# A change to a kernel

A Trainium2 kernel in raw Bass. Each change is traced through the code before it is run; then its result is given, and at the end why.

## The inputs

From the reference program:

~~~python
D_MODEL = 1024
BATCH = 1
SEQ = 256
DEPTH = 2
HEAD_DIM = 64
BRANCH_WIDTH = 512
N_BRANCH = 4
SSM_HEADS = 8
SSM_HEAD_DIM = 64
SSM_INNER = SSM_HEADS * SSM_HEAD_DIM
SSM_GROUPS = 2
SSM_STATE = 128
SSM_CONV = 4
SSM_CHUNK = 256
SSM_CONV_CH = SSM_INNER + 2 * SSM_GROUPS * SSM_STATE
FOX_HEADS = 8
MOBA_HEADS = 8
MOBA_BLOCK = 256
MOBA_TOPK = 3
MOBA_Q_BLOCK = 64
DSA_HEADS = 8
IDX_HEADS = 4
IDX_DIM = 64
DSA_TOPK = 256
Q_BLOCK = 128
ROPE_THETA = 10000.0
FFN_HIDDEN = -(-8 * D_MODEL // (3 * 256)) * 256
EPS = 1e-6
IN_SPLITS = (
    SSM_INNER, SSM_INNER, SSM_GROUPS * SSM_STATE, SSM_GROUPS * SSM_STATE, SSM_HEADS,
    FOX_HEADS * HEAD_DIM, FOX_HEADS * HEAD_DIM, FOX_HEADS * HEAD_DIM, FOX_HEADS,
    MOBA_HEADS * HEAD_DIM, MOBA_HEADS * HEAD_DIM, MOBA_HEADS * HEAD_DIM,
    DSA_HEADS * HEAD_DIM, DSA_HEADS * HEAD_DIM, DSA_HEADS * HEAD_DIM,
    IDX_HEADS * IDX_DIM, IDX_DIM, IDX_HEADS,
)
D_IN = sum(IN_SPLITS)
CTX_LEN = 256
GRID_W = 64
A_HEADS = 4
def setup_inputs(seed=0):
    out = dict(first_inputs(seed))
    for name, value in second_inputs(seed + 1).items():
        if name != "x":
            out[name + "_2"] = value
    return out
def setup_inputs(seed=0):
    import zlib
    import numpy as np
    out = dict(_drawn_inputs(seed))
    spreads = {}
    factors = {'b_gate': 4.639,
     'norm1_g_2': 3.804,
     'ln_v_g_2': 6.679,
     'ln_v_b_2': 8.0,
     'b_s_2': 8.0,
     'q_norm_g_2': 8.0,
     'k_norm_g_2': 8.0,
     'lam_q1_2': 3.173,
     'lam_k1_2': 197.168,
     'lam_q2_2': 6.094,
     'lam_k2_2': 189.168,
     'subln_g_2': 5.692,
     'conv_b_2': 8.0,
     'ln_c_g_2': 8.0,
     'ln_c_b_2': 37.693,
     'ffn_conv_b_2': 8.0,
     'norm2_g_2': 3.944}
    for name, (base, spread) in spreads.items():
        noise = np.random.default_rng([zlib.crc32(name.encode()), seed]).standard_normal(out[name].shape)
        drawn = base * np.exp(spread * noise) if base else spread * noise
        out[name] = jnp.asarray(drawn.astype(out[name].dtype))
    for name, factor in factors.items():
        out[name] = (out[name] * factor).astype(out[name].dtype)
    return out
~~~

## The kernel

This version passes the check below. Parts that the changes do not touch are left out, as marked.

~~~python
import math
from contextlib import ExitStack
import numpy as np
import concourse.bass as bass
from concourse import mybir
ALU = mybir.AluOpType
ACT = mybir.ActivationFunctionType
F32 = mybir.dt.float32
F32R = mybir.dt.float32r
AX_X = mybir.AxisListType.X
P = 128
D = 1024
KD = D // P
SEQ = 256
DEPTH = 2
EPS = 1e-6
NEG = -1e30
NW = 512
HD = 64
HEADS = 8
BW = HEADS * HD
C_Z, C_XBC, C_DT = 0, 512, 1536
C_FOX, C_FF = 1544, 3080
C_MOBA, C_DSA = 3088, 4624
C_IQ, C_IK, C_IW = 6160, 6416, 6480
D_IN = 6484
XBC = 1024
TAPS = 4
IDX_HEADS = 4
KEEP = 64
FFN = 2816
KF = FFN // P
BRANCHES = 4
A_W, B_W, C_W = 256, 512, 256
B_HEADS, B_V, B_QK = 4, 128, 64
C_Q, C_K, C_V, C_C = 512, 1024, 1536, 2048
IN_COLS = 2560
C_CONV = 31
PADC = C_CONV // 2
MODS = 6
RING_W, RING_S, AHEAD = 4, 4, 3
OPERAND_AT, OPERAND_STEP = 384, 512
SLAB_K = 2
FREE_BANKS = (4, 5, 6, 7)
def widths(n):
    return [(a, min(NW, n - a)) for a in range(0, n, NW)]
class Step:
    def __init__(self, kind, n=None, gain=None, x=None, sums0=None, out0=None, used=None, src=None, col=None,
                 waits=None, dst=None, kt=None, bank=None, hi=None, blocks=None, s=None, weight=None, layer=None, row=None,
                 w=None, act=None, tiles=None, banks=None, first=None, last=None, c=None, a=None, evac=None, turned=None,
                 ready=None, l=None, bank_t=None, xs=None, h=None, q=None, sums=None, ybanks=None, heads=None, g=None, br=None,
                 j=None, vcol=None, qt=None, mix=None, x0=None, f=None, war=None, silu=None, mc=None, gate=None, i=None,
                 k=None, lo=None, halves=None, sq0=None, ssq0=None, t=None, k0=None, sq=None, n0=None, pool=False, split=None,
                 d=None, after=()):
        self.kind = kind
        self.n, self.gain, self.x, self.sums0, self.out0, self.used, self.src, self.col, self.waits = n, gain, x, sums0, out0, used, src, col, waits
        self.dst, self.kt, self.bank, self.hi, self.blocks, self.s, self.weight, self.layer, self.row = dst, kt, bank, hi, blocks, s, weight, layer, row
        self.w, self.act, self.tiles, self.banks, self.first, self.last, self.c, self.a, self.evac = w, act, tiles, banks, first, last, c, a, evac
        self.turned, self.ready, self.l, self.bank_t, self.xs, self.h, self.q, self.sums, self.ybanks = turned, ready, l, bank_t, xs, h, q, sums, ybanks
        self.heads, self.g, self.br, self.j, self.vcol, self.qt, self.mix, self.x0, self.f = heads, g, br, j, vcol, qt, mix, x0, f
        self.war, self.silu, self.mc, self.gate, self.i, self.k, self.lo, self.halves, self.sq0 = war, silu, mc, gate, i, k, lo, halves, sq0
        self.ssq0, self.t, self.k0, self.sq, self.n0, self.pool, self.split, self.d = ssq0, t, k0, sq, n0, pool, split, d
        self.after = list(after)
class Planner:
    def __init__(self):
        self.steps = []
        self.uses = [0] * 8
        self.count = {}
        self.gemm_banks = 0
        self.turns = (0, 1, 2, 3)
        self.free = FREE_BANKS
        self.slabs = []
        self.first_slab, self.x_start = {}, {}
        self.dense = []
        self.mod_queue, self.mod_every, self.mod_since, self.mod_bank = [], 0, 0, 0
        self.mod_reads, self.mod_last = [], []
    def bank(self, b):
        k = self.uses[b]
        self.uses[b] += 1
        return (b, k)
    def misc(self):
        return self.bank(self.free[self.tick("free_turn") % len(self.free)])
    def gemm_bank(self):
        self.gemm_banks += 1
        return self.bank(self.turns[(self.gemm_banks - 1) % len(self.turns)])
    def gemm_turn(self):
        self.gemm_banks += 1
        return self.turns[(self.gemm_banks - 1) % len(self.turns)]
    def next_bank(self):
        return self.turns[self.gemm_banks % len(self.turns)]
    def tick(self, name, n=1):
        self.count[name] = self.count.get(name, 0) + n
        return self.count[name]
    def now(self, name):
        return self.count.get(name, 0)
    def add(self, kind, **k):
        st = Step(kind=kind, **k)
        self.steps.append(st)
        return st
def drained(*banks):
    return [(f"psum_free{b}", k + 1) for b, k in banks]
def interleave(a, b):
    out, i = [], 0
    for n, s in enumerate(a):
        out.append(s)
        while i < len(b) and (i + 1) * len(a) <= (n + 1) * len(b):
            out.append(b[i])
            i += 1
    return out + b[i:]
def weave(slabs, others):
    out, i = [], 0
    for at, st in others:
        while i < min(at, len(slabs)):
            out.append(slabs[i])
            i += 1
        out.append(st)
    return out + slabs[i:]
def gemm(pl, weight, layer, act, tiles, nk, col0, width, evac, row0=0, kt0=0, ready=(), turned=False, **more):
    steps = []
    hasdict = isinstance(ready, dict)
    for c, (a, w) in enumerate(widths(width)):
        banks = []
        for _ in range(w // P if turned else tiles):
            banks.append(pl.gemm_bank())
        for k in range(0, nk, SLAB_K):
            n = min(SLAB_K, nk - k)
            last = k + n == nk
            st = Step(kind="slab", s=len(pl.slabs), weight=weight, layer=layer, row=row0 + k, n=n, col=col0 + a, w=w,
                      act=act, kt=kt0 + k, tiles=tiles, banks=banks, first=k == 0, last=last, c=c, a=a, evac=evac,
                      turned=turned, **more)
            st.ready = []
            if c == 0 and hasdict:
                st.ready = [w for i in range(n) for w in ready.get(k + i, [])]
            elif c == 0 and k == 0:
                st.ready = list(ready)
            b, use = banks[-1]
            st.used = (f"psum_full{b}", use + 1) if last else ("slab_used", pl.tick("slab_used"))
            pl.slabs.append(st)
            st.d = len(pl.dense)
            pl.dense.append(st)
            steps.append(st)
            if pl.mod_every:
                pl.mod_since += 1
                if pl.mod_queue and pl.mod_since % pl.mod_every == 0:
                    st.after = mod_ride(pl, pl.mod_bank)
                elif pl.mod_since % pl.mod_every == pl.mod_gap:
                    st.after = mod_reader(pl, pl.mod_bank)
            elif (pl.mod_queue or pl.mod_last) and tiles == 2 and st.s >= 3 * RING_W:
                at, slabs_in = k // SLAB_K, -(-nk // SLAB_K)
                if pl.mod_queue and at % 4 == 0 and at + 3 < slabs_in:
                    st.after = mod_ride(pl, pl.next_bank())
                elif at % 4 == 2:
                    st.after = mod_reader(pl, pl.next_bank())
    return steps
MOD_COLS = list(range(0, 2 * KD)) + list(range(3 * KD, 5 * KD))
MOD_GATES = (list(range(2 * KD, 3 * KD)), list(range(5 * KD, 6 * KD)))
def mod_ride(pl, bank):
    l, c = pl.mod_queue.pop(0)
    n = len(pl.mod_reads) + len(pl.mod_last)
    st = Step(kind="slab", s=len(pl.slabs), weight="w_mod_2", layer=l, c=c, evac="mod", mc=n, banks=[pl.bank(bank)],
              first=True, last=True, war=pl.mod_reads[n - 2] if n >= 2 else [])
    b, use = st.banks[0]
    st.used = (f"psum_full{b}", use + 1)
    pl.slabs.append(st)
    pl.mod_last.append(st)
    return [st]
def mod_reader(pl, bank):
    if not pl.mod_last:
        return []
    st = pl.mod_last.pop(0)
    l, c, part = st.layer, st.c, st.c // KD
    bk = pl.bank(bank)
    pl.mod_reads.append([(f"psum_full{bk[0]}", bk[1] + 1)])
    if part in (2, 5):
        return [Step(kind="mod_gate", l=l, c=c, mc=st.mc, gate=part // 3, j=c % KD, waits=drained(*st.banks), banks=[bk])]
    steps = [Step(kind="mod_cols", l=l, c=c, mc=st.mc, waits=drained(*st.banks), banks=[bk])]
    if part in (1, 4) and c % KD == KD - 1:
        steps.append(Step(kind="mod_gain", l=l, i=part // 3, waits=drained(bk)))
    return steps
def plan_first(pl):
    pl.mod_queue = [(i, c) for i in range(DEPTH) for c in MOD_COLS]
    for l in range(DEPTH):
        def split(src, col, waits, dst, kt, blocks=2):
            bk = pl.misc()
            return Step(kind="split", src=src, col=col, waits=list(waits), dst=dst, kt=kt, bank=bk,
                        hi=pl.tick("split_hi"), blocks=blocks)
        def split_ready(ss):
            return {s.kt + i: drained(s.bank) for s in ss for i in range(s.blocks)}
        def norm(g):
            n = pl.tick("norms")
            x0 = pl.now("x_new")
            ss = [split("x", 256 * i, [("x_new", x0 - 2 + 2 * (i // 2))], "act", 2 * i) for i in range(4)]
            for st in ss:
                st.gain = g
            pl.steps += ss
            pl.add("norm", n=n, x=x0)
            return n, split_ready(ss)
        def postnorm(g, out):
            n = pl.now("postnorms")
            pl.tick("postnorms")
            for st in out:
                st.g = n
            st = pl.add("postnorm", n=n, gain=g, x0=pl.now("x_new"), mix=drained(*out[-1].banks))
            pl.tick("x_new", 4)
        nm, ready = norm(2 * l)
        u = gemm(pl, "w_in", l, "act", 2, KD, 0, D_IN, "u", ready=ready, i=nm)
        per = KD // SLAB_K
        merged = {}
        def u_upto(col):
            return drained(*u[((col - 1) // NW) * per].banks)
        def branch_splits(n, waits):
            return [split("y", 256 * g, waits, "y%d" % (n % 2), 2 * g) for g in range(2)]
        conv = Step(kind="conv", l=l, banks=[pl.bank(b) for b in FREE_BANKS], waits=u_upto(C_DT))
        decay = dict(l=l, waits=u_upto(C_FF + HEADS), bank=pl.bank(4), bank_t=pl.bank(5))
        cb = Step(kind="cb", l=l, banks=[pl.bank(6), pl.bank(7)], xs=[pl.bank(4), pl.bank(5)])
        ssm = [(14, conv)] + [(14 + k, Step(kind="conv_tap", l=l, k=k)) for k in range(1, TAPS)]
        ssm += [(14 + TAPS, Step(kind="conv_silu", l=l)), (30, Step(kind="decay", **decay)), (35, Step(kind="decay_sum", **decay)),
               (36, Step(kind="decay_turn", **decay)), (37, cb)]
        if l == 0:
            ssm.append((10, Step(kind="cond")))
        ybanks = [pl.bank(6), pl.bank(7)]
        for h in range(HEADS + 1):
            at = 38 + (3 * h + 1) // 2
            if h:
                head = dict(l=l, h=h - 1, q=l * HEADS + h - 1, ybanks=ybanks)
                ssm.append((at + (1 if h < HEADS else 0), Step(kind="ssm_m", **head)))
                ssm.append((min(at + 2, 38 + (3 * HEADS + 1) // 2), Step(kind="ssm_b", **head)))
            if h < HEADS:
                ssm.append((at, Step(kind="ssm_a", l=l, h=h, q=l * HEADS + h, bank=pl.bank(4 + h % 2),
                                     sums=drained(decay["bank_t"]))))
        ssm.sort(key=lambda v: v[0])
        ssm.append((len(u) - 1, Step(kind="ssm_y", l=l, ybanks=ybanks)))
        ssm_splits = branch_splits(0, [("ssm_out", 4 * (l + 1))])
        def attention(br, qcol, waits):
            banks = [pl.bank(b) for b in FREE_BANKS]
            steps = [Step(kind="qkT", l=l, br=br, col=qcol, banks=banks, waits=waits)]
            base = pl.now("heads")
            pl.tick("heads", HEADS)
            for i in range(HEADS + 3):
                for kind, h in (("attn_s", i), ("attn_v", i - 3), ("attn_t", i - 2), ("attn_e", i)):
                    if 0 <= h < HEADS:
                        q = base + h
                        steps.append(Step(kind=kind, l=l, br=br, h=h, q=q, vcol=qcol + 2 * BW + h * HD,
                                          bank=None if kind == "attn_e" else pl.bank(4 + q % 2 + (0 if kind == "attn_s" else 2)),
                                          waits=drained(*banks) if kind == "attn_s" else
                                          u_upto(qcol + 3 * BW) if kind == "attn_v" else []))
            return steps, [("attn_bank", steps[-1].bank)]
        def head_out(steps):
            return drained(*[s.bank for s in steps if s.kind == "attn_v"][-2:])
        def gates(n, j):
            g = pl.now("gates")
            pl.tick("gates")
            return gemm(pl, "w_gate", l, "act", 2, KD, n * D + j * NW, NW, "gate", g=g, br=n, j=j, i=nm,
                        war=[("merged", merged.get(g - 2, 0))])
        def proj(n, j, ready):
            g = base_gate + 2 * n + j
            ps = gemm(pl, "w_branch", l, "y%d" % (n % 2), 2, BW // P, j * NW, NW, "proj", row0=n * (BW // P),
                      ready=ready, g=g, br=n, j=j)
            if n:
                merged[g] = pl.tick("merged", 2)
            return ps
# ... lines 262 to 273 left out
        for t in range(2):
            more = dict(l=l, qt=t, banks=rels[t], waits=drained(*ids), q=2 * l + t)
            idx.append(Step(kind="idx", **more))
            (keep if t else idx).append(Step(kind="idx_sum", **more))
            keep += [Step(kind="idx_top", l=l, qt=t, k=k) for k in range(0, KEEP // 8, 2)]
            keep.append(Step(kind="idx_mask", l=l, qt=t))
        moba, _ = attention("moba", C_MOBA, roped[:1])
        beside = []
        for st in moba:
            beside += [st] + ([keep.pop(0)] if st.kind == "attn_v" and keep else [])
        moba_splits = branch_splits(2, head_out(moba))
        dsa, _ = attention("dsa", C_DSA, roped[1:2])
        dsa_splits = branch_splits(3, head_out(dsa))
        y = [drained(*[s.bank for s in ss]) for ss in (ssm_splits, fox_splits, moba_splits, dsa_splits)]
        g = gates(0, 0)
        pl.steps += g[:2] + ssm_splits + g[2:]
        pl.steps += interleave(proj(0, 0, y[0]) + gates(0, 1) + proj(0, 1, y[0]) + gates(1, 0), fox)
        g = gates(1, 1)
        first = len(pl.slabs)
        pl.steps += fox_splits + interleave(g + proj(1, 0, y[1]) + proj(1, 1, y[1]) + gates(2, 0),
                                            idx + beside)
        g = gates(2, 1)
        pl.steps += moba_splits + keep + interleave(g + proj(2, 0, y[2]) + proj(2, 1, y[2]) + gates(3, 0), dsa)
        g = gates(3, 1)
        for st in pl.slabs[first:-len(g)]:
            st.pool = st.evac != "mod" and st.s % 3 == 0
        pl.steps += dsa_splits + g + proj(3, 0, y[3]) + proj(3, 1, y[3])
        ms = [split("scr", 256 * g, [("merged", pl.now("merged"))], "ym", 2 * g) for g in range(4)]
        pl.steps += ms
        out = gemm(pl, "w_out", l, "ym", 2, KD, 0, D, "mix", ready=split_ready(ms))
        pl.steps += out
        postnorm(2 * l, out)
        nm, ready = norm(2 * l + 1)
        hidden, waiting, ups = [], [], {}
        pl.last_ffn, pl.x_ffn = len(pl.slabs), pl.now("x_new")
        for c, (a, w) in enumerate(widths(FFN)):
            f = pl.now("hidden")
            pl.tick("hidden")
            g = gemm(pl, "w_ffn_in", l, "act", 2, KD, a, w, "silu", ready=ready if c == 0 else (), f=f, i=nm,
                     war=drained(*ups[c - 2]) if c >= 2 else [])
            pl.steps += interleave(g, waiting)
            up = gemm(pl, "w_ffn_in", l, "act", 2, KD, FFN + a, w, "up", f=f, i=nm, silu=g[0].banks,
                      war=[(f"psum_full{b}", k + 1) for b, k in [s.bank for s in hidden if s.c == c - 2]])
            pl.steps += up
            ups[c] = up[0].banks
            waiting = []
            for k in range(0, w, 2 * P):
                st = split("hb%d" % (f % 2), k, drained(*ups[c]), "hid", (a + k) // P, min(2, (w - k) // P))
                st.c = c
                waiting.append(st)
            hidden += waiting
        pl.steps += waiting
        out = gemm(pl, "w_ffn_out", l, "hid", 2, KF, 0, D, "mix", ready=split_ready(hidden))
        pl.steps += out
        postnorm(2 * l + 1, out)
def plan_second(pl):
    assert not pl.mod_queue and not pl.mod_last
    pl.mod_bank, pl.mod_gap, pl.turns = 7, 2, (0, 1, 2, 3)
    for l in range(DEPTH):
        T = 4 if l == 0 else 2
        pl.x_start[l] = pl.now("x_new")
        def norm(i, tiles, summed):
            n = pl.tick("norms2")
            if not summed:
                pl.tick("norm2_sums", 2 * tiles)
            pl.add("norm2", n=n, tiles=tiles, x=pl.now("x_new"), sums=pl.now("norm2_sums"), first=not summed)
            out = pl.tick("xn_out", tiles)
            ss = [Step(kind="modsplit", l=l, i=i, k=k, tiles=tiles, bank=pl.misc(), waits=[("xn_out", out)],
                       hi=pl.tick("split2_hi"), lo=pl.tick("mod_lo"),
                       halves=[("mod_half", pl.tick("mod_half"))] if tiles == 4 else []) for k in range(KD)]
            pl.steps += ss
            return {st.k: [("mod_lo", st.lo)] for st in ss}
        ready = norm(0, 4, l > 0)
        pl.first_slab[l] = len(pl.slabs)
        def project(col, tiles, ready=()):
            return gemm(pl, "w_in_2", l, "act2", tiles, KD, col, NW, "p", ready=ready)
        def landed(*products):
            return drained(*[b for g in products for b in g[-1].banks])
        gc = project(C_C, T, ready)
        gq = project(C_Q, T)
        gk = project(C_K, 4)
        ga = project(0, T)
        gv = project(C_V, 4)
        cglu = Step(kind="cglu", l=l, tiles=T, waits=landed(gc))
        ct = Step(kind="cT", l=l, tiles=T, banks=[pl.misc(), pl.misc()])
        taps = [PADC] + [k for k in range(C_CONV) if k != PADC]
        parts = [Step(kind="c_taps", l=l, tiles=T, banks=ct.banks, n=taps[i:i + 4], last=i + 4 >= C_CONV)
                 for i in range(0, C_CONV, 4)]
        qk = []
        for i, (g, tiles, at) in enumerate(((gq, T, 8), (gk, 4, 13))):
            more = dict(l=l, i=i, tiles=tiles, waits=landed(g), sq0=pl.now("qk_sq"))
            pl.tick("qk_sq", tiles)
            qk.append((at, Step(kind="qk_sums", **more)))
            qk += [(at + 1 + t, Step(kind="qk_scale", t=t, **more)) for t in range(tiles)]
        qkt = Step(kind="qkT2", l=l, tiles=T, sq0=pl.now("qk_sq"), banks=[pl.misc() for _ in range(8)])
        gelu = Step(kind="gelu", l=l, tiles=T, waits=landed(ga))
        def ln(col, g, waits):
            n = pl.tick("lns")
            more = dict(l=l, tiles=T, col=col, g=g, n=n, sq=pl.tick("ln_sq", T), waits=waits)
            return Step(kind="ln", **more), Step(kind="ln_scale", **more)
        aln = ln(A_W, 0, [("gelu_out", l + 1)])
        others = [(5, cglu), (6, ct)] + [(at, st) for at, st in zip((7, 7, 11, 12, 12, 17, 17, 18), parts)]
        others += qk + [(17, gelu), (18, qkt), (18, aln[0]), (19, aln[1])]
        others.sort(key=lambda v: v[0])
        pl.steps += weave(gc + gq + gk + ga + gv, others)
        att, subs, pending = [], [], []
        units = [(t, h) for t in range(T) for h in range(B_HEADS)]
        base = pl.now("units")
        pl.tick("units", len(units))
        made = {}
        pl.turns = (0, 1)
        for i in range(len(units) + 3):
            for kind, u in (("att2_s", i), ("att2_v", i - 3), ("att2_t", i - 2), ("att2_e", i), ("att2_m", i - 1)):
                if not 0 <= u < len(units):
                    continue
                t, h = units[u]
                banks = {"att2_s": (4, 5) if u % 2 else (6, 7), "att2_m": (), "att2_e": (), "att2_t": (2,), "att2_v": (3,)}[kind]
                st = Step(kind=kind, l=l, t=t, h=h, q=base + u, k0=0 if t < 2 else 2, banks=[pl.bank(b) for b in banks])
                made[kind, u] = st
                if kind == "att2_e":
                    st.banks = made["att2_s", u].banks
                if kind == "att2_s":
                    st.waits = drained(*qkt.banks)
                elif kind == "att2_m":
                    st.waits = drained(*made["att2_s", u].banks)
                elif kind == "att2_v":
                    st.waits = drained(*made["att2_t", u].banks) + landed(gv)
                att.append(st)
                if kind == "att2_v":
                    att += pending[:1]
                    del pending[:1]
                    if h == B_HEADS - 1:
                        subs.append(Step(kind="subln", l=l, t=t, n=pl.tick("subs"), waits=drained(st.banks[0])))
                        att.append(subs[-1])
                        for part in ("subln_root", "subln_scale"):
                            pending.append(Step(kind=part, l=l, t=t, n=subs[-1].n))
        att += pending
        agate = Step(kind="agate", l=l, tiles=T, n=aln[0].n, banks=[pl.gemm_bank(), pl.gemm_bank()])
        pl.mod_queue = [(l, c) for c in MOD_GATES[0]]
        stream = [agate] + mod_ride(pl, pl.gemm_turn()) + mod_ride(pl, pl.gemm_turn())
        for i in range(2, KD + 2):
            stream += mod_reader(pl, pl.gemm_turn())
            if i < KD:
                stream += mod_ride(pl, pl.gemm_turn())
            if i == 3:
                cback = Step(kind="cback", l=l, tiles=T, banks=[pl.gemm_bank() for i in range(T // 2)])
                cln = ln(C_C, 2, drained(*cback.banks))
                stream += [cback, cln[0]]
            if i == 5:
                stream += [cln[1], Step(kind="csilu", l=l, tiles=T, n=cln[0].n)]
        pl.steps += interleave(stream, att)
        pl.turns = (0, 1, 2, 3)
        order = [0, 1, 6, 7, 2, 3, 4, 5]
        cols = [0, P] + [C_Q + P * i for i in range(4)] + [C_C, C_C + P]
        done = {0: drained(*agate.banks), 6: [("csilu_out", l + 1)], 2: [("subln_out", subs[-1].n)]}
        ss = [Step(kind="ysplit", l=l, k=k, col=cols[k], tiles=T, bank=pl.misc(), waits=done.get(k, []),
                   hi=pl.tick("split2_hi")) for k in order]
        pl.steps += ss
        def residual(weight, act, nk, g, ready, summed):
            out = gemm(pl, weight, l, act, T, nk, 0, D, "res", ready=ready, g=g)
            for st in out:
                st.first = st.first
                if st.last:
                    st.x0, st.sums, st.l = pl.now("x_new"), pl.now("norm2_sums"), summed
                    pl.tick("x_new", T)
                    if summed:
                        pl.tick("norm2_sums", T)
            pl.steps += out
        residual("w_out_2", "act2", KD, 0, {st.k: drained(st.bank) for st in ss}, True)
        ready = norm(1, T, True)
        pl.mod_queue, pl.mod_every, pl.mod_since = [(l, c) for c in MOD_GATES[1]], 5, 0
        base = pl.now("hid_lo")
        pl.turns = tuple(range(7))
# ... lines 447 to 453 left out
        pl.mod_every = 0
        pl.turns = (0, 1, 2, 3)
# ... lines 456 to 458 left out
SUB_EXP = 10
CONSTS, PARAMS = 8, 3 + DEPTH
LAM_INIT = [0.8 - 0.6 * math.exp(-0.3 * l) for l in range(DEPTH)]
ROWS = 2 * HEADS + 2 * HEADS + BW
def build(nc, A, out, second=True):
    pl = Planner()
# ... lines 465 to 467 left out
    pl.steps = [one for st in pl.steps for one in [st] + st.after]
    slabs, dense = pl.slabs, pl.dense
    for st in dense:
        name = "slab_split_pool" if st.pool else "slab_split"
        st.split = (name, pl.tick(name))
    with ExitStack() as ctx:
        def sb(name, shape, dt=F32, stack=ctx):
            return stack.enter_context(nc.sbuf_tensor(name, shape, dt))
        sems = {}
        def sem(name):
            if name not in sems:
                sems[name] = ctx.enter_context(nc.semaphore(name))
            return sems[name]
        def need(eng, waits):
            for name, value in waits:
                if value > 0:
                    eng.wait_ge(sem(name), value)
        def fill(eng, bank):
            need(eng, [(f"psum_free{bank[0]}", bank[1])])
        def filled(eng, bank):
            need(eng, [(f"psum_full{bank[0]}", bank[1] + 1)])
        def full(bank):
            return sem(f"psum_full{bank[0]}")
        def free(bank):
            return sem(f"psum_free{bank[0]}")
# ... lines 493 to 495 left out
        x = sb("x", [P, 4, D])
        ident = sb("ident", [P, P])
        tri = sb("tri", [P, P])
        ones = sb("ones", [P, P])
# ... lines 500 to 514 left out
        def at_offset(name, stack):
            n = (OPERAND_AT - nc.sbuf_base) % OPERAND_STEP
            if n:
                sb(name, [P, n // 4], F32, stack)
        at_offset("pad_common", ctx)
        psum = ctx.enter_context(nc.psum_tensor("psum", [P, 8, 512], F32))
# ... lines 521 to 524 left out
        U = sb("U", [P, 2, D_IN], F32, one)
# ... lines 526 to 569 left out
        def conv(j):
            return U[:, j // 4, C_XBC + (j % 4) * SEQ:C_XBC + (j % 4 + 1) * SEQ]
        def conv_half(t):
            return U[:, t, C_XBC:C_XBC + 4 * SEQ]
        def stationary(act, kt, t, lo):
            if act == "act":
                return (act_l if lo else act_h)[:, kt, t * P:(t + 1) * P]
            if act == "hid":
                return (hid_l if lo else hid_h)[:, kt, t * P:(t + 1) * P]
            if act == "act2":
                return (act2_l if lo else act2_h)[:, kt, t * P:(t + 1) * P]
            if act == "hid2":
                return (hid2_l if lo else hid2_h)[:, kt, t * P:(t + 1) * P]
            o = 4 if act == "y1" else 0
            return (y_l if lo else y_h)[:, o + kt, t * P:(t + 1) * P]
        def split_into(st, lo):
            n = st.blocks
            if st.dst == "act":
                return (act_l if lo else act_h)[:, st.kt:st.kt + n, :]
            if st.dst == "hid":
                return (hid_l if lo else hid_h)[:, st.kt:st.kt + n, :]
            o = 4 if st.dst == "y1" else 0
            return (y_l if lo else y_h)[:, o + st.kt:o + st.kt + n, :]
        def split_from(st, k, t):
            a = st.col + k * P
            if st.src == "x":
                return x[:, t, a:a + P]
            if st.src == "scr":
                return scr[:, t, a:a + P]
            if st.src == "y":
                return ybuf[:, t, a:a + P]
            return hb[:, int(st.src[2]), t, a:a + P]
        def bank3(bk, n=2):
            return psum[:, bk[0], 0:n * SEQ].rearrange("p (k n) -> p k n", k=n)
# ... lines 604 to 638 left out
        def bmod(l):
            return cols2[:, l, 0:48]
        def ng(l):
            return cols2[:, l, 48:64].rearrange("p (i k) -> p i k", i=2)
        def bs(l, h):
            return cols2[:, l, 64 + h:65 + h]
        def ctap(l, b, k):
            return cols2[:, l, 68 + b * 32 + k:69 + b * 32 + k]
        def ftap(l, kb, k):
            return cols2[:, l, 132 + kb * 4 + k:133 + kb * 4 + k]
        def lnrow(g):
            return rows2[:, g * 256:(g + 1) * 256]
# ... lines 651 to 653 left out
        def tap_views(st, b, k):
            n, d = st.tiles * P, k - PADC
            o, src = (c[:, b, 0:n].rearrange("p (s n) -> p s n", n=SEQ) for c in (cacc, cin))
            to, fr = slice(max(0, -d), SEQ - max(0, d)), slice(max(0, d), SEQ + min(0, d))
            return o[:, :, to], src[:, :, fr], ctap(st.l, b, k)
        def lower_halves(eng, st):
            eng.wait_ge(sem("slab_rounded"), st.d + 1)
            i = st.d % RING_S
            eng.tensor_tensor(wlo[:, i, 0:st.n, 0:st.w], wraw[:, st.s % RING_W, 0:st.n, 0:st.w],
                              whi[:, i, 0:st.n, 0:st.w].bitcast(F32), ALU.subtract).then_inc(sem(st.split[0]), 1)
        conv_first = [st for st in pl.steps if st.kind == "conv"][0]
        block = ctx.enter_context(nc.Block())
        GAINS = ["norm_mix_post", "norm_ffn_post"]
        @block.sync
        def _(sp):
            sp.dma_start(x[:, 0:2, :], A["x"].rearrange("a (t p) d -> p (a t) d", p=P)).then_inc(sem("start_landed"), 16)
            sp.dma_start(ident[:, :], A["consts"][:, 0:P]).then_inc(sem("start_landed"), 16)
            sp.dma_start(ngain[:, :, :], A["pre_gains"]).then_inc(sem("start_landed"), 16)
            def load_parameters():
# ... lines 673 to 692 left out
            def load_gain(n):
                if n >= 1:
                    need(sp, users[n - 1].mix)
                g = users[n].gain
                sp.dma_start(gains[:, 0, :], A[GAINS[g % 2]][g // 2].partition_broadcast(P)
                             ).then_inc(sem("gain_landed"), 16)
            def load_layer(l):
                need(sp, [("x_new", pl.x_start[l])])
                for g in range(2):
                    row = A["b_mod_2"][l, (2 + 3 * g) * D:(3 + 3 * g) * D]
                    for i in range(2):
                        sp.dma_start(gates2[:, g, i, :], row.partition_broadcast(P)).then_inc(sem("rows2_landed"), 16)
                sp.dma_start(rows2[:, :], A["rows_2"][l].partition_broadcast(P)).then_inc(sem("rows2_landed"), 16)
                sp.dma_start(wsT[:, :, :], A["w_s_turned"][l]).then_inc(sem("rows2_landed"), 16)
# ... lines 707 to 743 left out
            def done(ins):
                nonlocal steps
                steps += 1
                ins.then_inc(sem("pool_step"), 1)
                pool.wait_ge(sem("pool_step"), steps)
            def rstds(out, ssq, width, ready):
                done(pool.tensor_scalar(out, ssq, 1.0 / width, EPS, ALU.mult, ALU.add))
                pool.tensor_tensor(out, out, minus_half[:, 0:out.shape[1]], ALU.pow).then_inc(sem(ready), 1)
# ... lines 752 to 824 left out
        def _(act):
            taps_done = 0
            def round_slab(s):
                if s >= len(slabs) or slabs[s].evac == "mod":
                    return
                st, d = slabs[s], slabs[s].d
                act.wait_ge(sem(f"slab_landed{s % RING_W}"), 16 * (s // RING_W + 1))
                if d >= RING_S:
                    need(act, [dense[d - RING_S].used])
                nc.scalar.activation(whi[:, d % RING_S, 0:st.n, 0:st.w], wraw[:, s % RING_W, 0:st.n, 0:st.w],
                                     ACT.Copy).then_inc(sem("slab_rounded"), 1)
            act.wait_ge(sem("start_landed"), 16 * 3)
            round_slab(0)
            for st in pl.steps:
# ... lines 839 to 976 left out
                if st.kind == "csilu":
                    act.wait_ge(sem("ln_out"), st.n)
                    v = p[:, 0:st.tiles, C_C:C_C + C_W]
                    nc.scalar.activation(v, v, ACT.Silu).then_inc(sem("csilu_out"), 1)
                if st.kind == "gelu":
                    need(act, st.waits)
                    v = p[:, 0:st.tiles, 0:2 * A_W]
# ... lines 984 to 1064 left out
        def _(dve):
            steps = 0
            def step(ins):
                nonlocal steps
                steps += 1
                ins.then_inc(sem("dve_step"), 1)
            def settle():
                dve.wait_ge(sem("dve_step"), steps)
            def split_slab(s):
                if s < len(slabs) and slabs[s].evac != "mod" and not slabs[s].pool:
                    lower_halves(dve, slabs[s])
# ... lines 1076 to 1079 left out
            for st in pl.steps:
# ... lines 1081 to 1325 left out
                if st.kind == "ln":
                    T = st.tiles
# ... lines 1328 to 1335 left out
                if st.kind == "ln_scale":
                    T = st.tiles
# ... lines 1338 to 1538 left out
                    settle()
                    step(dve.tensor_scalar(kcnt[:, 0:1], kcnt[:, 0:1], -1.0, float(KEEP), ALU.mult, ALU.add))
                    settle()
                    step(dve.scalar_tensor_tensor(m, m, kcnt[:, 0:1], sc, ALU.is_le, ALU.mult))
                    settle()
                    step(dve.tensor_tensor(m, m, wk, ALU.add))
                    settle()
                    step(dve.tensor_scalar(m, m, -1.0, -NEG, ALU.add, ALU.mult))
                    settle()
                    step(dve.tensor_tensor(m, m, cm, ALU.add))
                    settle()
        @block.tensor
        def _(pe):
            def dot(out, lhsT, rhs, start=True, stop=True):
                return nc.tensor.matmul(out, lhsT, rhs, start=start, stop=stop)
            def turn(out, src):
                return nc.tensor.transpose(out, src, ident[:, :])
            pe.wait_ge(sem("start_landed"), 16 * 3)
            for st in pl.steps:
                if st is conv_first:
                    pe.wait_ge(sem("consts_landed"), 16 * CONSTS)
                if st.kind == "slab" and st.evac == "mod":
                    pe.wait_ge(sem("cond_silu"), 1)
                    pe.wait_ge(sem(f"slab_landed{st.s % RING_W}"), 16 * (st.s // RING_W + 1))
                    bk = st.banks[0]
                    fill(pe, bk)
                    w = wraw[:, st.s % RING_W, :, :].rearrange("p k n -> p (k n)")
                    for k in range(KD):
                        r = 32 * (k % 4)
                        ins = dot(psum[r:r + 32, bk[0], 0:P], condm[:, k, :], w[:, k * P:(k + 1) * P], k < 4, k >= 4)
                    ins.then_inc(full(bk), 1)
                elif st.kind == "slab" and st.turned:
                    need(pe, st.ready)
                    need(pe, [st.split])
                    i, n = st.d % RING_S, st.tiles * P
                    for j, bk in enumerate(st.banks):
                        if st.first:
                            fill(pe, bk)
                        out = psum[:, bk[0], 0:n]
                        for k in range(st.n):
                            hi, lo = (w[:, i, k, j * P:(j + 1) * P] for w in (whi, wlo))
                            dot(out, hi, act2_h[:, st.kt + k, 0:n], st.first and k == 0, False)
                            dot(out, hi, act2_l[:, st.kt + k, 0:n], False, False)
                            ins = dot(out, lo, act2_h[:, st.kt + k, 0:n], False, st.last and k == st.n - 1)
                        if st.last:
                            ins.then_inc(full(bk), 1)
                    if not st.last:
                        ins.then_inc(sem("slab_used"), 1)
                elif st.kind == "slab":
                    need(pe, st.ready)
                    need(pe, [st.split])
                    i = st.d % RING_S
                    for t, bk in enumerate(st.banks):
                        if st.first:
                            fill(pe, bk)
                        out = psum[:, bk[0], 0:st.w]
                        for k in range(st.n):
                            hi = stationary(st.act, st.kt + k, t, False)
                            lo = stationary(st.act, st.kt + k, t, True)
                            dot(out, hi, whi[:, i, k, 0:st.w], st.first and k == 0, False)
                            dot(out, hi, wlo[:, i, k, 0:st.w], False, False)
                            ins = dot(out, lo, whi[:, i, k, 0:st.w], False, st.last and k == st.n - 1)
                        if st.last:
                            ins.then_inc(full(bk), 1)
                    if not st.last:
                        ins.then_inc(sem("slab_used"), 1)
                if st.kind == "mod_cols":
                    need(pe, st.waits)
                    fill(pe, st.banks[0])
                    dot(psum[:, st.banks[0][0], 0:2], modrow[:, st.mc % 2, :], stream[:, :]).then_inc(full(st.banks[0]), 1)
                if st.kind == "mod_gate":
                    need(pe, st.waits)
                    bk = st.banks[0]
                    fill(pe, bk)
                    for i in range(2):
                        ins = dot(psum[:, bk[0], i * P:(i + 1) * P], stream[:, i:i + 1].to_broadcast([P, P]),
                                  modrow[:, st.mc % 2, :])
                    ins.then_inc(full(bk), 1)
                if st.kind in ("modsplit", "ysplit"):
                    need(pe, st.waits)
                    fill(pe, st.bank)
                    a = st.k * P if st.kind == "modsplit" else st.col
                    for t in range(st.tiles):
                        ins = turn(psum[:, st.bank[0], t * P:(t + 1) * P], p[:, t, a:a + P])
                    ins.then_inc(full(st.bank), 1)
                if st.kind == "qkT2":
                    pe.wait_ge(sem("qk_normed"), st.sq0)
                    for i, bk in enumerate(st.banks):
                        fill(pe, bk)
                        for t in range(4 if i >= 4 else st.tiles):
                            ins = turn(psum[:, bk[0], t * P:(t + 1) * P], p[:, t, C_Q + i * P:C_Q + (i + 1) * P])
                        ins.then_inc(full(bk), 1)
                if st.kind == "att2_s":
                    need(pe, st.waits)
                    for m, bk in enumerate(st.banks):
                        fill(pe, bk)
                        o = slice(m * B_QK, (m + 1) * B_QK)
                        dot(psum[:, bk[0], 0:(4 - st.k0) * P], qT[o, st.h, st.t * P:(st.t + 1) * P], kT[o, st.h, st.k0 * P:]
                            ).then_inc(full(bk), 1)
                if st.kind == "att2_t":
                    pe.wait_ge(sem("att2_mix"), st.q + 1)
                    fill(pe, st.banks[0])
                    for j in range(4 - st.k0):
                        ins = turn(psum[:, st.banks[0][0], j * P:(j + 1) * P], e2[:, st.q % 2, 0, j * P:(j + 1) * P])
                    ins.then_inc(full(st.banks[0]), 1)
                if st.kind == "att2_v":
                    need(pe, st.waits)
                    fill(pe, st.banks[0])
                    n = 4 - st.k0
                    for j in range(n):
                        ins = dot(psum[:, st.banks[0][0], 0:B_V], aT[:, st.q % 2, j * P:(j + 1) * P],
                                  p[:, st.k0 + j, C_V + st.h * B_V:C_V + (st.h + 1) * B_V], j == 0, j == n - 1)
                    ins.then_inc(full(st.banks[0]), 1)
                if st.kind == "cT":
                    pe.wait_ge(sem("c_glu"), st.l + 1)
                    for b, bk in enumerate(st.banks):
                        fill(pe, bk)
                        for t in range(st.tiles):
                            a = C_C + C_W + b * P
                            ins = turn(psum[:, bk[0], t * P:(t + 1) * P], p[:, t, a:a + P])
                        ins.then_inc(full(bk), 1)
                if st.kind == "cback":
                    pe.wait_ge(sem("c_conv"), st.l + 1)
                    pe.wait_ge(sem("c_added"), (C_CONV - 1) * (st.l + 1))
                    for i, bk in enumerate(st.banks):
                        fill(pe, bk)
                        for t in range(2):
                            for b in range(2):
                                ins = turn(psum[:, bk[0], (2 * t + b) * P:(2 * t + b + 1) * P],
                                           cacc[:, b, (2 * i + t) * P:(2 * i + t + 1) * P])
                        ins.then_inc(full(bk), 1)
                if st.kind == "agate":
                    pe.wait_ge(sem("ln_out"), st.n)
                    for i, bk in enumerate(st.banks):
                        fill(pe, bk)
                        for j in range(2):
                            h, n = 2 * i + j, st.tiles * HD
                            ins = dot(psum[:, bk[0], j * n:(j + 1) * n], wsT[:, h, :],
                                      p[:, 0:st.tiles, A_W + h * HD:A_W + (h + 1) * HD])
                        ins.then_inc(full(bk), 1)
# ... lines 1679 to 1695 left out
                if st.kind == "decay_sum":
                    pe.wait_ge(sem("decay_rates"), st.l + 1)
                    fill(pe, st.bank)
                    b, n = st.bank[0], 2 * HEADS
                    dot(psum[:, b, 0:n], tri[:, :], da16[:, 0, :])
                    dot(psum[:, b, n:2 * n], ones[:, :], da16[:, 0, :], True, False)
                    dot(psum[:, b, n:2 * n], tri[:, :], da16[:, 1, :], False, True).then_inc(full(st.bank), 1)
                if st.kind == "decay_turn":
                    need(pe, drained(st.bank))
# ... lines 1705 to 1708 left out
                if st.kind == "cb":
                    pe.wait_ge(sem("conv_silu"), 3 * st.l + 2)
                    for g, bk in enumerate(st.banks):
                        fill(pe, bk)
                        dot(psum[:, bk[0], 0:SEQ], conv(4 + g)[:, 0:P], conv(6 + g))
                        dot(psum[:, bk[0], SEQ:SEQ + P], conv(4 + g)[:, P:], conv(6 + g)[:, P:]).then_inc(full(bk), 1)
                    for t, bk in enumerate(st.xs):
                        fill(pe, bk)
# ... lines 1717 to 1719 left out
                if st.kind == "ssm_a":
                    need(pe, st.sums)
                    fill(pe, st.bank)
                    dot(psum[:, st.bank[0], 0:SEQ], ident[0:16, st.h:st.h + 1].to_broadcast([16, P]), cst[:, :]
                        ).then_inc(full(st.bank), 1)
                if st.kind == "ssm_b":
# ... lines 1726 to 1731 left out
                    v0, v1 = (xdt[:, t, h * HD:(h + 1) * HD] for t in range(2))
                    first = dot(y0, probT[:, i, 0:P], v0)
                    dot(y1, probT[:, i, P:SEQ], v0, True, False)
                    last = dot(y1, probT[:, i, SEQ:], v1, False, True)
                    if h == HEADS - 1:
                        first.then_inc(full(st.ybanks[0]), 1)
# ... lines 1738 to 1740 left out
                if st.kind == "attn_s":
# ... lines 1742 to 1746 left out
                    for t, (c, n) in enumerate(((0, P), (P, SEQ))):
                        out = psum[:, b, c:c + n]
                        ins = dot(out, q[:, t * P:(t + 1) * P], k[:, 0:n], True, not fox)
                        if fox:
                            ins = dot(out, negsel[:, HEADS + h:HEADS + h + 1].to_broadcast([16, P]), cst[:, 0:n],
                                      False, True)
                    ins.then_inc(full(st.bank), 1)
# ... lines 1754 to 1759 left out
                if st.kind == "attn_v":
# ... lines 1761 to 1763 left out
                    v0, v1 = (U[:, t, st.vcol:st.vcol + HD] for t in range(2))
                    dot(o[:, 0:HD], pt[:, 0:P], v0)
                    dot(o[:, HD:], pt[:, P:2 * P], v0, True, False)
                    dot(o[:, HD:], pt[:, 2 * P:], v1, False, True).then_inc(full(st.bank), 1)
                if st.kind == "idxT":
                    need(pe, st.waits)
# ... lines 1770 to 1777 left out
                if st.kind == "idx":
                    need(pe, st.waits)
                    n = P * (st.qt + 1)
                    for i, bk in enumerate(st.banks):
                        fill(pe, bk)
                        for j in range(2):
                            ins = dot(psum[:, bk[0], j * n:(j + 1) * n],
                                      idT[i * HD:(i + 1) * HD, j, st.qt * P:(st.qt + 1) * P],
                                      idT[i * HD:(i + 1) * HD, 2, 0:n])
# ... lines 1787 to 1808 left out
def prepare(inputs):
    f = {k: np.asarray(v) for k, v in inputs.items()}
    A = {k: f[k] for k in ("x", "norm_mix_post", "norm_ffn_post", "w_in", "w_gate",
# ... lines 1812 to 1823 left out
    def column(v, *shape):
        v = v.reshape(DEPTH, -1, v.shape[-1] // P, P).transpose(0, 3, 2, 1)
        return v.reshape(DEPTH, P, -1)
# ... lines 1827 to 1836 left out
def kernel(**inputs):
    import concourse.bacc as bacc
    from concourse.bass_utils import run_bass_kernel_spmd as run
    nc = bacc.Bacc("TRN2", target_bir_lowering=False, num_devices=1, dynamic_dma_scratch_size=1024)
    arrays = prepare(inputs)
    A = {k: nc.dram_tensor("in_" + k, v.shape, mybir.dt.from_np(v.dtype), kind="ExternalInput").ap() for k, v in arrays.items()}
    out = nc.dram_tensor("out", (1, SEQ, D), F32, kind="ExternalOutput").ap()
    build(nc, A, out, second=True)
    return run(nc, [{"in_" + k: v for k, v in arrays.items()}], core_ids=[0]).results[0]["out"]
~~~

## The check

Each version is built for the chip and then run in the instruction-level simulator with its race detector on. The run must end, and the outputs must be finite and agree with the reference within bounds. A version can fail by a data race, a semaphore race, a deadlock, NaN or inf, wrong values, a read of memory that it has not written, or a refusal by the build. The simulator fills memory that was never written with NaN and refuses most reads of bytes that still belong to an earlier tile.

## Change 1, to the kernel above

~~~diff
--- before.py
+++ after.py
@@ -97,6 +97,8 @@
         st = Step(kind=kind, **k)
         self.steps.append(st)
         return st
+def warm(pl, n):
+    return Step(kind="warm", n=n, waits=[("psum_free7", pl.uses[7])])
 def drained(*banks):
     return [(f"psum_free{b}", k + 1) for b, k in banks]
 def interleave(a, b):
@@ -189,6 +191,8 @@
         def norm(g):
             n = pl.tick("norms")
             x0 = pl.now("x_new")
+            if n > 1:
+                pl.steps.append(warm(pl, 14))
             ss = [split("x", 256 * i, [("x_new", x0 - 2 + 2 * (i // 2))], "act", 2 * i) for i in range(4)]
             for st in ss:
                 st.gain = g
@@ -338,6 +342,7 @@
                 pl.tick("norm2_sums", 2 * tiles)
             pl.add("norm2", n=n, tiles=tiles, x=pl.now("x_new"), sums=pl.now("norm2_sums"), first=not summed)
             out = pl.tick("xn_out", tiles)
+            pl.steps.append(warm(pl, 40 if l == i == 0 else 24))
             ss = [Step(kind="modsplit", l=l, i=i, k=k, tiles=tiles, bank=pl.misc(), waits=[("xn_out", out)],
                        hi=pl.tick("split2_hi"), lo=pl.tick("mod_lo"),
                        halves=[("mod_half", pl.tick("mod_half"))] if tiles == 4 else []) for k in range(KD)]
@@ -365,6 +370,7 @@
             pl.tick("qk_sq", tiles)
             qk.append((at, Step(kind="qk_sums", **more)))
             qk += [(at + 1 + t, Step(kind="qk_scale", t=t, **more)) for t in range(tiles)]
+        hot = warm(pl, 56 if l == 0 else 40)
         qkt = Step(kind="qkT2", l=l, tiles=T, sq0=pl.now("qk_sq"), banks=[pl.misc() for _ in range(8)])
         gelu = Step(kind="gelu", l=l, tiles=T, waits=landed(ga))
         def ln(col, g, waits):
@@ -373,7 +379,7 @@
             return Step(kind="ln", **more), Step(kind="ln_scale", **more)
         aln = ln(A_W, 0, [("gelu_out", l + 1)])
         others = [(5, cglu), (6, ct)] + [(at, st) for at, st in zip((7, 7, 11, 12, 12, 17, 17, 18), parts)]
-        others += qk + [(17, gelu), (18, qkt), (18, aln[0]), (19, aln[1])]
+        others += qk + [(17, gelu), (18, hot), (18, qkt), (18, aln[0]), (19, aln[1])]
         others.sort(key=lambda v: v[0])
         pl.steps += weave(gc + gq + gk + ga + gv, others)
         att, subs, pending = [], [], []
@@ -1602,6 +1608,10 @@
                             ins.then_inc(full(bk), 1)
                     if not st.last:
                         ins.then_inc(sem("slab_used"), 1)
+                if st.kind == "warm":
+                    need(pe, st.waits)
+                    for i in range(st.n):
+                        dot(psum[:, 7, 0:P], ident[:, :], ident[:, :])
                 if st.kind == "mod_cols":
                     need(pe, st.waits)
                     fill(pe, st.banks[0])
~~~

### Trace

1. The hunks, in order.
- `warm(pl, n)`: builds a Step of kind "warm" with `n` and `waits=[("psum_free7", pl.uses[7])]`. It takes no bank use.
- `norm(g)` in plan_first: adds `warm(pl, 14)` ahead of the splits when `n > 1`.
- `norm(i, ...)` in plan_second: adds 40 or 24 after the norm2 step and before the modsplits are built.
- `hot`: 56 or 40, built just before `qkt`.
- `others`: `(18, hot)` placed ahead of `(18, qkt)`.
- PE: a branch waits, then issues `st.n` matmuls `ident x ident` into `psum[:, 7, 0:P]`. No semaphore is incremented.

2. Construction. `Step.__init__` takes `n` and `waits` by keyword, and `after=()` becomes an empty list, so the flattening `[st] + st.after` works. The handlers shown dispatch on `st.kind`, so other engines skip "warm"; parts of those handlers are left out.

3. What does the wait value mean? `bank(b)` returns `(b, k)` with k the old count, and `fill` waits for `psum_free{b} >= k`. If bank 7 has had 5 uses (k = 0..4), `uses[7]` is 5, which is exactly the wait of the next owner (7, 5). So warm runs only when every use planned so far has been drained. The value is frozen at the `warm()` call. The question is whether planning order matches PE order at each site: a use planned earlier but issued later would deadlock; one planned later but issued earlier would be overwritten.

4. plan_first site. First trip: `n = 1`, no warm. Trip n = 2 (l = 0, before the FFN): everything built with banks so far (ssm, attention, idx, the `ms` splits, `out`) has been put on `pl.steps`, visibly for `fox`, `moba`, `dsa` and the splits; the u weaving is left out. `warm` is appended before `split(...)` calls `misc()`, so the splits' own use of 7 is not counted. Trip n = 3: `pl.steps += waiting`, then `out`, precede it. Mod rides here use `pl.next_bank()`, out of turns 0..3, not 7. The four splits take four consecutive `misc()` turns, so one of them waits for the same count moments later.

5. plan_second norms. `pl.add("norm2")`, then `warm`, then the modsplits are created. For l = 0, i = 0, all plan_first steps are earlier, and the assertion says no ride is pending. For i = 1, the att2 steps, ysplits and residual are already on the list; `mod_every` is set only after this norm. For l = 1, i = 0, bank 7 was used by FFN rides and readers (`mod_bank` 7); the end of that phase is partly left out, but the steps hang on slabs that precede. Could the freeing engine need a later PE step? Eight modsplits walk banks 4..7 twice, so within four splits the same count is needed anyway; the splits in between use other banks and do not release an old use of 7. No cycle is seen.

6. hot. Banks of `ct` are taken earlier and its step sits at 6; `qkt` takes eight misc banks after `hot` is built. The sort is stable: at 18 come the last `c_taps` part, then `hot`, `qkt`, `aln[0]`. The weave has 20 slabs (five products of four), so 18 falls inside, after cT at 6. The projections use banks 0..3. Does hot wait for something only `qkt` enables? Its count equals that of `qkt`'s first use of bank 7, and all of cT's consumers are listed at or before it. The remaining slabs 18 and 19 are not needed to drain bank 7. This closes the deadlock suspicion.

7. PE against PE. Warm writes are followed by the next owner on the same engine. The Trainium skill's PSUM page says matmuls start and complete in program order and PSUM writes land in issue order. So the next owner's writes land after warm's, and its `psum_full7` increment, on its own matmul, also comes after them.

8. PE against readers. Readers of bank 7 increment `psum_free7` when done; warm waits for the total of all uses, so no count from a later use can fill in, as later uses are later on PE. A bank collision would need a reader still active; the total excludes it.

9. Accumulate bits. `dot` defaults to start and stop true, so each warm matmul is its own group; it clears bank 7's bits, but no group is open there. The next owners (transposes, qkT2, split) start afresh; mod rides start each quadrant with `k < 4`. The ident values left in columns 0:128 are overwritten before being read.

10. Operands. `ident` is fp32 [128, 128] in SBUF, landed under `start_landed` >= 48, which PE waits for at the top. The output is 512 bytes per partition in one bank. Legal; nothing reads the result.

11. Forecast: the riskiest access is warm's write to bank 7 outside the use count, closed by `waits=[("psum_free7", pl.uses[7])]` taken at the right planning points. No fault was found; the omitted lines leave a small remainder, deadlock first. The version should pass.

Verdict before the run: it passes the check (chance of passing: 92 in 100).

### Result

The version passed the check. It also gave the right result on a Trainium2 chip.

## Why change 1 passed

A near version deadlocked:

~~~text
DeadlockException: Deadlock detected!
simulate(): machine quiescent with 63 timeline(s) still parked — deadlock:
  core 0 I-12968: parked on SemWait { wait: SyncWait { sync_type: semaphore, id: 137, ant_name: Some("psum_free7"), wait_mode: sem_ge_imm, wait_value: Some(36), wait_reg: None }, receive_overhead_ns: 29 }
  core 0 I-1595: parked on SemWait { wait: SyncWait { sync_type: semaphore, id: 126, ant_name: Some("norm_sums"), wait_mode: sem_ge_imm, wait_value: Some(4), wait_reg: None }, receive_overhead_ns: 35 }
[cut]
~~~

From that version to this one:

~~~diff
--- before.py
+++ after.py
@@ -192,9 +192,9 @@
             n = pl.tick("norms")
             x0 = pl.now("x_new")
+            if n > 1:
+                pl.steps.append(warm(pl, 14))
             ss = [split("x", 256 * i, [("x_new", x0 - 2 + 2 * (i // 2))], "act", 2 * i) for i in range(4)]
             for st in ss:
                 st.gain = g
-            if n > 1:
-                pl.steps.append(warm(pl, 14))
             pl.steps += ss
             pl.add("norm", n=n, x=x0)
@@ -371,4 +371,5 @@
             qk.append((at, Step(kind="qk_sums", **more)))
             qk += [(at + 1 + t, Step(kind="qk_scale", t=t, **more)) for t in range(tiles)]
+        hot = warm(pl, 56 if l == 0 else 40)
         qkt = Step(kind="qkT2", l=l, tiles=T, sq0=pl.now("qk_sq"), banks=[pl.misc() for _ in range(8)])
         gelu = Step(kind="gelu", l=l, tiles=T, waits=landed(ga))
@@ -379,5 +380,5 @@
         aln = ln(A_W, 0, [("gelu_out", l + 1)])
         others = [(5, cglu), (6, ct)] + [(at, st) for at, st in zip((7, 7, 11, 12, 12, 17, 17, 18), parts)]
-        others += qk + [(17, gelu), (18, warm(pl, 56 if l == 0 else 40)), (18, qkt), (18, aln[0]), (19, aln[1])]
+        others += qk + [(17, gelu), (18, hot), (18, qkt), (18, aln[0]), (19, aln[1])]
         others.sort(key=lambda v: v[0])
         pl.steps += weave(gc + gq + gk + ga + gv, others)
~~~

The riskiest point is the frozen value in `waits=[("psum_free7", pl.uses[7])]`. It must count only uses of bank 7 issued before the warm step.

In the passing version `pl.steps.append(warm(pl, 14))` runs before the four splits call `misc()`, and `hot` is built before `qkt` takes its eight banks. Each wait therefore equals the one the next owner of bank 7 makes in `fill`.

The near version built the splits first. Four consecutive `misc()` turns give bank 7 to one of them, so `uses[7]` included that split, yet the warm step was listed before `pl.steps += ss`. PE would then wait for the draining of a split queued behind that wait.

The message shows `psum_free7` at 36. Counting fox like `moba` and `dsa`, the lines give 35 uses of bank 7 through the second norm's splits, with idx lines left out, so the site is likely norm n = 2. The `norm_sums` wait is likely a neighbour's stall; its lines are left out.

The inline warm beside `qkt` held the same fault: it was built after `qkt`'s eight banks, two of them bank 7, and sorted ahead of it. That site was not run to its own stall. The deciding rule, in-order waits on one engine against a count fixed at planning, comes from the code.

The trace in hindsight. The forecast was right. Step 3 decided it by asking whether planning order matches PE order. Step 4 ("`warm` is appended before `split(...)` calls `misc()`") and step 6 ("banks of `ct` are taken earlier", with `hot` built before `qkt`) closed it at exactly the two places where the near version differs. Recounted: 20 slabs, 18 of them issued before `hot`, and two uses of bank 7 inside `qkt`.

Steps 2, 4 and 5 leaned partly on left-out lines: the other engines' handlers, the u weaving, and the end of the FFN phase. The pass settles those doubts for the simulator, and the reported correct chip run settles the outcome there.

To carry over. When a planner adds a step whose semaphore wait is read from a running use count, check that every use counted when the step is built is also issued before it on that engine, especially where banks are reserved for steps listed later.
